# A change to a kernel

A Trainium2 kernel in raw Bass. Each change is traced through the code before it is run; then its result is given, and at the end why.

## The inputs

From the reference program:

~~~python
D_MODEL = 1024
BATCH = 1
SEQ = 512
DEPTH = 2
DEC_BATCH = 8
DEC_SEQ = 8
PAST_LEN = 4096
PAGE_SIZE = 128
N_MIXERS = 2
N_LAYERS_A = (DEPTH + 1) // 2
N_LAYERS_B = DEPTH // 2
PLE_DIM = 256
CONV_W = 4
D_RNN = 1536
N_BLOCKS_A = 6
BLOCK_A = D_RNN // N_BLOCKS_A
LRU_C = 8.0
INNER_M = 2 * D_MODEL
N_HEADS_M = 4
HEAD_DIM_M = INNER_M // N_HEADS_M
QKV_BLOCK = 4
N_QKV_BLOCKS = INNER_M // QKV_BLOCK
CHUNK_M = 64
D_FF = ((8 * D_MODEL + 3 * 256 - 1) // (3 * 256)) * 256
EPS = 1e-6
kernel_name = "hybrid_rglru_mlstm_decoder_step"
~~~

The reference program's inputs, by name, type and shape:

~~~text
x_prompt: float32 [1, 512, 1024]
x_sample: float32 [8, 8, 1024]
state_rglru_conv: float32 [1, 8, 3, 1536]
state_rglru_h: float32 [1, 8, 1536]
state_mlstm_conv: float32 [1, 8, 3, 2048]
state_mlstm_C: float32 [1, 8, 4, 512, 512]
state_mlstm_n: float32 [1, 8, 4, 512]
state_mlstm_m: float32 [1, 8, 4]
p_prompt: float32 [2, 1, 512, 256]
p_sample: float32 [2, 8, 8, 256]
norm_mix: float32 [2, 1024]
norm_ffn: float32 [2, 1024]
norm_final: float32 [1024]
rg_w_in: float32 [1, 1024, 3072]
rg_conv_w: float32 [1, 4, 1536]
rg_conv_b: float32 [1, 1536]
rg_w_r: float32 [1, 6, 256, 256]
rg_b_r: float32 [1, 1536]
rg_w_i: float32 [1, 6, 256, 256]
rg_b_i: float32 [1, 1536]
rg_lambda: float32 [1, 1536]
rg_w_out: float32 [1, 1536, 1024]
ml_w_in: float32 [1, 1024, 4096]
ml_conv_w: float32 [1, 4, 2048]
ml_conv_b: float32 [1, 2048]
ml_w_q: float32 [1, 512, 4, 4]
ml_w_k: float32 [1, 512, 4, 4]
ml_w_v: float32 [1, 512, 4, 4]
ml_w_gates: float32 [1, 6144, 8]
ml_b_gates: float32 [1, 8]
ml_norm: float32 [1, 2048]
ml_w_out: float32 [1, 2048, 1024]
ffn_w_up: float32 [2, 1024, 5632]
ffn_w_down: float32 [2, 2816, 1024]
ple_w_proj: float32 [2, 256, 1024]
ple_w_gate: float32 [2, 1024, 1024]
ple_b_gate: float32 [2, 1024]
~~~

## The kernel

This version passes the check below. Parts that the changes do not touch are left out, as marked.

~~~python
import itertools
from contextlib import ExitStack, contextmanager
import concourse.bass as bass
from concourse import mybir
F32 = mybir.dt.float32
F32R = mybir.dt.float32r
ALU = mybir.AluOpType
ACT = mybir.ActivationFunctionType
ds = bass.ds
P = 128
D_MODEL, SEQ, DEC_B, DEC_S = 1024, 512, 8, 8
N_STOK = DEC_B * DEC_S
GROUP_T = N_STOK // 2
T = SEQ + N_STOK
# ... lines 15 to 18 left out
HEADS, HD = 4, 512
CX, CR, CI, CF = D_MODEL // P, D_RNN // P, INNER // P, D_FF // P
GROUPS = [(0, 8), (8, 8), (16, 6)]
EPS = 1e-6
# ... lines 23 to 30 left out
RING = 4
FIRST = 1
# ... lines 33 to 39 stand in the diff
STATE_JOBS = 4
X_PAIRS_DONE = 6 * CX // 2
# ... lines 42 to 56 left out
def head_order(h):
    tail = [("u2", UNIT_BANKS), ("ds", (1,)), ("pv2", (2,)), ("pv3", (3,)), ("n0", (0,)), ("u3", UNIT_BANKS), ("den", (2,)),
            ("u4", UNIT_BANKS), ("cp0", (3,)), ("hp", (2,)), ("u5", UNIT_BANKS), ("cp1", (1,)), ("u6", UNIT_BANKS), ("cp2", (2,)),
# ... lines 60 to 66 stand in the diff
                       "cp3": (2,), "nt": (1,)}.get(name, banks)) for name, banks in tail]
    return [("qt", UNIT_BANKS), ("qs", (0,)), ("ks", (1,)), ("v0", (2,)), ("v1", (3,)), ("kt", UNIT_BANKS), ("vs", (0, 1)), ("v2", (2,)),
            ("hn", (3,)), ("st", (4, 5)), ("v3", (2,)), ("v4", (3,)), ("sc0", (1,)), ("u0", UNIT_BANKS), ("sc13", (2,)), ("sc2s", (3,)),
            ("u1", UNIT_BANKS), ("r0", (1,)), ("r1", (2,)), ("r2", (3,)), ("r3", (1,)), ("pv0", (2,)), ("pv1", (3,))] + tail
PIECES = [(h - 1 if name == "hn" else h, name, banks) for h in range(HEADS) for name, banks in head_order(h)] + [(HEADS - 1, "hn", (4,))]
BANKS = {(h, name): banks for h, name, banks in PIECES}
DONE = {(h, name): i + 1 for i, (h, name, _) in enumerate(PIECES)}
DIAG_USED = [max(DONE[h, name] for name in ("v4", "qt", "qs", "kt", "ks", "vs")) for h in range(HEADS)]
def at(h, name):
    return BANKS[h, name][0]
FREED = {(h, name, b): sum(b in banks for _, _, banks in PIECES[:i + 1])
# ... lines 78 to 80 left out
class Tally:
    looped = None
    def __init__(self, step=1):
        self.step, self.at, self.k, self.j, self.per = step, 0, 0, None, 0
    def adv(self, n=1):
        if self.j is None:
            assert Tally.looped is None, "a tally that the loop doesn't know"
            self.at += n
        else:
            self.k += n
        return self.now()
    def now(self):
        if self.j is None or not self.per:
            return (self.at + self.k) * self.step
        return self.j * (self.per * self.step) + (self.at + self.k) * self.step
# ... lines 96 to 108 left out
def hybrid_trunk(nc, I, O):
    ctx = ExitStack()
    with ctx:
        def sb_in(stack, name, shape, dt=F32):
            return stack.enter_context(nc.sbuf_tensor(name, shape, dt))
# ... lines 114 to 116 left out
        def sem(name, credit=0):
            s = ctx.enter_context(nc.semaphore(name))
            credits[id(s)] = credit
            return s
# ... lines 121 to 129 left out
        SQUARE_SUM = sb("SQUARE_SUM", [P, 2, T])
        SQUARES = sb("SQUARES", [P, 2, T])
# ... lines 132 to 136 left out
        EPS_COL = sb("EPS_COL", [P, 1])
# ... lines 138 to 157 left out
        def above(stack, name, kb):
# ... lines 159 to 167 stand in the diff
            above(pr, "weightsr", 24 + 36 + 36 + 36)
# ... lines 169 to 188 left out
        with ExitStack() as p0:
# ... lines 190 to 197 left out
            TANH_T = sb_in(p0, "TANH_T", [P, 2, T])
# ... lines 199 to 217 left out
        with ExitStack() as p2:
# ... lines 219 to 228 left out
            K_T = sb_in(p2, "K_T", [P, 4, T])
            Q_T = sb_in(p2, "Q_T", [P, 4, T])
# ... lines 231 to 240 left out
            EXP_ROW = sb_in(p2, "EXP_ROW", [HEADS, T])
# ... lines 242 to 249 left out
        EXP_NEG_M, DEN, SCALE_F = SQUARE_SUM[:, 0, :], SQUARE_SUM[:, 1, :], SQUARES[:, 1, :]
# ... lines 251 to 255 left out
        ROWS_KEPT = nc.dram_tensor("rows_kept", [HEADS, 2 * T + N_STOK], F32).ap()
        def old_w(h):
            return rows_of[h % 2][:, 2, :]
        ps = ctx.enter_context(nc.psum_tensor("ps", [P, 8, 512], F32))
# ... lines 260 to 270 left out
        act_step, dve_step, pool_step = sem("act_step"), sem("dve_step"), sem("pool_step")
# ... lines 272 to 293 left out
        piece_done = sem("piece_done")
        bank_freed = [sem(f"bank{i}_freed") for i in range(8)]
        wbd_ready, sel_ready, v_stack_in, k_stack_in = sem("wbd_ready"), sem("sel_ready"), sem("v_stack_in"), sem("k_stack_in")
# ... lines 297 to 302 stand in the diff
        c_loaded = [sem(f"c_loaded{i}") for i in range(CSLOTS)]
        c_stored = [sem(f"c_stored{i}", 16 * FIRST) for i in range(CSLOTS)]
        sd_ready, h_done = sem("sd_ready"), sem("h_done")
# ... lines 306 to 314 left out
        RB = RSTD[:, :].rearrange("p (h n) -> p h n", h=2).unsqueeze(1).broadcast_to([P, 2, 2, HALF_T])
# ... lines 316 to 324 left out
        def _(sp):
# ... lines 326 to 329 left out
            def slab(src):
# ... lines 331 to 334 left out
                sp.dma_start(W_RAW[:, s], src).then_inc(raw_loaded[s], 16)
# ... lines 336 to 339 left out
            def rg_slab(src, own, dve_own):
# ... lines 341 to 346 left out
                sp.dma_start(W_RAW[:, s], src).then_inc(raw_loaded[s], 16)
# ... lines 348 to 378 left out
            def ffn(layer):
                up, down = I["ffn_w_up"][layer], I["ffn_w_down"][layer]
                for g0, gn in GROUPS:
# ... lines 382 to 385 left out
                    ks = gn // 2
# ... lines 387 to 426 left out
            def store_c(n):
# ... lines 428 to 430 left out
                for bank in (4 + 2 * half, 5 + 2 * half):
                    sp.wait_ge(bank_freed[bank], FREED[h, f"u{u}", bank])
                sp.dma_start(O["ml_C_s"][0, b:b + 2, h, kc * P:kc * P + P, :].rearrange("b p v -> p b v"),
                             C_HALVES[:, slot]).then_inc(c_stored[slot], 16)
            def store_cp(h, half):
                for kc in (2 * half, 2 * half + 1):
                    bank = BANKS[h, f"cp{kc}"][0]
                    sp.wait_ge(bank_freed[bank], FREED[h, f"cp{kc}", bank])
                sp.dma_start(O["ml_C_p"][0, 0, h, 256 * half:256 * half + 256, :].rearrange("(k p) v -> p k v", p=P),
                             C_PROMPT[:, 2 * half:2 * half + 2, :]).then_inc(cp_stored[half], 16)
            def spread_rows(h):
                for name in ("den", "ds"):
                    bank = at(h - 1, name)
                    sp.wait_ge(bank_freed[bank], FREED[h - 1, name, bank])
                sp.wait_ge(piece_done, DONE[h - 1, "ds"])
                sp.dma_start(PROBS[:, 0:SEQ], ROWS_KEPT[h:h + 1, 0:SEQ].broadcast_to([P, SEQ])).then_inc(rows_spread, 16)
                sp.dma_start(EXP_NEG_M[:, 0:SEQ], ROWS_KEPT[h:h + 1, T:T + SEQ].broadcast_to([P, SEQ])).then_inc(rows_spread, 16)
                for k, c0 in enumerate((SEQ, T + SEQ, 2 * T)):
                    sp.dma_start(rows_of[h % 2][:, k, :], ROWS_KEPT[h:h + 1, c0:c0 + N_STOK].broadcast_to([P, N_STOK])).then_inc(rows_spread, 16)
            sp.wait_ge(slab_used, lo_t.now() + DVE_SLABS + 2 * RING)
# ... lines 451 to 453 left out
            sp.dma_start(ROWS_KEPT[:, 0:T], MAX_ROW[:, :]).then_inc(rows_stored, 16)
            sp.dma_start(ROWS_KEPT[:, T:2 * T], EXP_ROW[:, :]).then_inc(rows_stored, 16)
            sp.dma_start(ROWS_KEPT[:, 2 * T:2 * T + N_STOK], OLD_W_ROW[:, :]).then_inc(rows_stored, 16)
            sp.wait_ge(rows_stored, 48)
            for h in range(HEADS):
                for v in range(2 * UNITS):
                    n = 2 * UNITS * h + v
                    if n == HALVES - 2:
                        for slot in RAW_SLOTS:
# ... lines 463 to 509 left out
        def _(pool):
            slabs, step, conv_t, sq_t, misc = Tally(), Tally(), Tally(), Tally(), Tally()
# ... lines 512 to 514 left out
            def split_lo():
# ... lines 516 to 521 left out
                pool.tensor_tensor(W_LO[:, s], W_RAW[:, s], W_HI[:, s].bitcast(F32), ALU.subtract).then_inc(lo_ready, 1)
            def clear_acc():
                pool.memset(SQUARE_SUM[:, :, :], 0.0).then_inc(acc_clear, 1)
            def add_sq():
                pool.wait_ge(sq_ready, sq_t.adv())
                pool.tensor_tensor(SQUARE_SUM[:, :, :], SQUARE_SUM[:, :, :], SQUARES[:, :, :], ALU.add).then_inc(acc_ready, 1)
# ... lines 528 to 530 left out
            pool.wait_ge(pool_step, step.adv())
# ... lines 532 to 540 left out
            pool.memset(EPS_COL[:, :], EPS).then_inc(const_ready, 1)
            pool.wait_ge(const_ready, 1)
            def keep(t, pattern, base, mult):
                pool.affine_select(out=t, in_=t, compare_op=ALU.is_ge, fill=0.0, base=base, pattern=pattern,
                                   channel_multiplier=mult).then_inc(pool_step, 1)
                pool.wait_ge(pool_step, step.adv())
# ... lines 547 to 558 left out
            def rg_pads(c0):
                pool.tensor_copy(
                    XB_PAD[:, :, XB0:XB0 + DEC_B * SEG].rearrange("p m (b t) -> p m b t", b=DEC_B)[:, :, :, 0:TAIL],
                    RG_STATE_IN[:, ds(c0, 2), 0:24].rearrange("p m (b t) -> p m b t", b=DEC_B)).then_inc(pads_ready, 1)
# ... lines 563 to 611 left out
            def ffn(gh=G_HI, gl=G_LO):
                for g, (g0, gn) in enumerate(GROUPS):
# ... lines 614 to 618 left out
                    ks = gn // 2
# ... lines 620 to 642 left out
            def link(ins):
                ins.then_inc(pool_step, 1)
                pool.wait_ge(pool_step, step.adv())
# ... lines 646 to 704 left out
            def v_stack(h):
                for g in range(2):
                    t0 = SEQ + g * GROUP_T
# ... lines 708 to 712 left out
            def key_tokens(h):
                bank = at(h, "ks")
                pool.wait_ge(bank_freed[bank], FREED[h, "ks", bank])
                for g in range(2):
                    t0 = SEQ + g * GROUP_T
# ... lines 718 to 764 left out
        def _(act):
            slabs, step, sq_t, misc, jobs = Tally(), Tally(), Tally(), Tally(), Tally()
# ... lines 767 to 770 left out
            def link(ins):
                ins.then_inc(act_step, 1)
                act.wait_ge(act_step, step.adv())
# ... lines 774 to 786 left out
            def prep(c0, gain, hi, norm=True):
                act.wait_ge(x_ready, xr.adv())
                stand_alone(act)
                for m in range(2):
                    if gain is None:
                        ins = act.activation(hi[:, ds(c0 + m, 1), :], X[:, ds(c0 + m, 1), :], ACT.Copy)
                    else:
                        ins = act.activation(hi[:, ds(c0 + m, 1), :], X[:, ds(c0 + m, 1), :], ACT.Copy,
                                             scale=VECS1[:, ds(gain + c0 + m, 1)])
# ... lines 796 to 802 left out
            def std(s):
                uses[s].adv()
                act.wait_ge(misc_done, misc.adv() + FIRST)
                act.activation(RSTD[:, :].rearrange("p (h n) -> p h n", h=2), ps[:, 4 * s:4 * s + 2, 0:HALF_T], ACT.Sqrt,
                               bias=EPS_COL[:, :], scale=1.0 / D_MODEL).then_inc(psum_freed[s], 1)
# ... lines 808 to 940 left out
            def ffn(last_out, gh):
                for g, (g0, gn) in enumerate(GROUPS):
                    with loop(act, gn // 2, {**split_per(8), jobs: 8, uses[0]: 1, uses[1]: 1, blk: 1}) as j:
# ... lines 944 to 955 left out
                        act.activation(gh[:, ds(2 * j, 2), :], GATED[:, :, :], ACT.Copy).then_inc(y_hi, 1)
                    ks = gn // 2
# ... lines 958 to 968 left out
            def ple(layer, P_HI, P_PROJ, gain, dst, acc0):
                act.wait_ge(misc_done, misc.adv() + FIRST)
                act.activation(P_HI[:, :, 0:SEQ], ps[:, 0:4:2, 0:SEQ], ACT.Copy)
                act.activation(P_HI[:, :, SEQ:T], ps[:, 1:4:2, 0:N_STOK], ACT.Copy).then_inc(pt_hi, 1)
                uses[0].adv()
                for m in range(4):
# ... lines 975 to 978 left out
                    act.activation(pair4(P_PROJ[:, 2 * m:2 * m + 2, :]), psum4(s), ACT.Copy).then_inc(psum_freed[s], 1)
                act.wait_ge(acc_clear, acc0)
                def body(j):
                    for m in range(2):
# ... lines 983 to 988 left out
                        act.wait_ge(x_ready, xr.now())
# ... lines 990 to 994 left out
                        if dst is None:
                            act.wait_ge(x_ready, xr.adv())
                            act.wait_ge(acc_ready, sq_t.adv() - 1)
                            act.activation(SQUARES[:, :, :], X[:, ds(4 * j + 2 * m, 2), :], ACT.Square).then_inc(sq_ready, 1)
# ... lines 999 to 1010 left out
            def ml_pads(n):
                if n:
                    act.wait_ge(conv_done, RG_N + n + FIRST)
                act.activation(XM_PAD[:, :, XB0:XB0 + DEC_B * SEG].rearrange("p m (b t) -> p m b t", b=DEC_B)[:, :, :, 0:TAIL],
                               ML_CONV_IN[:, 2 * n:2 * n + 2, :].rearrange("p m (b t) -> p m b t", b=DEC_B), ACT.Copy).then_inc(pads_ready, 1)
            def value(h, i):
                n, bank = TOKEN_TILES[i][1], at(h, f"v{i}")
                act.wait_ge(piece_done, DONE[h, f"v{i}"])
                act.activation(V_ROWS[0:n, i, :], ps[0:n, bank, :], ACT.Copy).then_inc(bank_freed[bank], 1)
            ml_pads(0)
            for n in range(8):
# ... lines 1022 to 1030 left out
                act.activation(ms, samples[:, :, :, TAIL:SEG], ACT.Copy).then_inc(xm_copied, 1)
                act.activation(ML_CONV_OUT[:, 2 * n:2 * n + 2, 0:24].rearrange("p m (b t) -> p m b t", b=DEC_B), samples[:, :, :, DEC_S:SEG], ACT.Copy)
                act.activation(ML_CONV_OUT[:, 2 * n:2 * n + 2, 24:27], XM_PAD[:, :, XB0 - TAIL:XB0], ACT.Copy).then_inc(tails_out, 1)
# ... lines 1034 to 1043 left out
            def query(h, c):
                bank = BANKS[h, "qt"][c]
                act.wait_ge(piece_done, DONE[h, "qt"])
                act.activation(Q_T[:, c, 0:SEQ], ps[:, bank, :], ACT.Copy).then_inc(bank_freed[bank], 1)
            def sample_columns(h, name, t):
                bank = at(h, name)
                act.wait_ge(piece_done, DONE[h, name])
                act.activation(t[:, :, SEQ:T], ps[:, bank, 0:4 * N_STOK].rearrange("p (c t) -> p c t", c=4), ACT.Copy)\
                    .then_inc(bank_freed[bank], 1)
            def value_stack(h):
                b0 = at(h, "vs")
                act.wait_ge(piece_done, DONE[h, "vs"])
# ... lines 1056 to 1059 left out
            def key_stack(h):
                act.wait_ge(piece_done, DONE[h, "st"])
                act.wait_ge(lo_rows, 1)
                for g, bank in enumerate(BANKS[h, "st"]):
                    ins = act.activation(KW_STACK[:, g, :], ps[:, bank, :], ACT.Copy, scale=LO_ROWS[:, 0:1])
                ins.then_inc(kw_hi, 1)
            def exps_(h):
                act.wait_ge(e_ready, h + 1)
                act.activation(PROBS[:, :], PROBS[:, :], ACT.Exp, scale=-1.0)
                act.activation(own_probs[h % 2], own_probs[h % 2], ACT.Exp, scale=-1.0).then_inc(exp_done, 1)
            def weighted_keys(h):
                for i in range(4):
                    bank = at(h, f"r{i}")
                    act.wait_ge(piece_done, DONE[h, f"r{i}"])
                    act.activation(K_WEIGHTED[:, i, :], ps[:, bank, :], ACT.Copy, scale=KEY_COLS[:, i, h + 4:h + 5])\
                        .then_inc(bank_freed[bank], 1)
            def prompt_values(h, v):
                bank = at(h, f"pv{v}")
                act.wait_ge(piece_done, DONE[h, f"pv{v}"])
                act.activation(XC[:, 4 * h + v, 0:SEQ], ps[:, bank, :], ACT.Copy).then_inc(bank_freed[bank], 1)
            def sample_values(h, g):
                act.wait_ge(piece_done, DONE[h, f"n{g}"])
                act.activation(NUM_ROWS[:, g, :], ps[:, 0, :], ACT.Copy).then_inc(bank_freed[0], 1)
            def squares(h):
                act.wait_ge(bank_freed[at(h, "pv3")], FREED[h, "pv3", at(h, "pv3")])
                act.activation(Q_T[:, :, 0:SEQ], XC[:, 4 * h:4 * h + 4, 0:SEQ], ACT.Square).then_inc(squares_p, 1)
            def prompt_state(h, kc):
                bank = at(h, f"cp{kc}")
                act.wait_ge(piece_done, DONE[h, f"cp{kc}"])
                if h:
                    act.wait_ge(cp_stored[kc // 2], 16 * h)
                act.activation(C_PROMPT[:, kc, :], ps[:, bank, :], ACT.Copy).then_inc(bank_freed[bank], 1)
# ... lines 1092 to 1098 stand in the diff
                act.activation(N_PROMPT[:, h, :], ps[:, bank, 0:4], ACT.Copy).then_inc(bank_freed[bank], 1)
                prompt_state(h, 3)
# ... lines 1101 to 1103 left out
                act.wait_ge(piece_done, DONE[h, "nt"])
                act.activation(XC[:, 4 * h:4 * h + 4, SEQ:T], ps[:, bank, 0:4 * N_STOK].rearrange("p (v t) -> p v t", v=4), ACT.Copy)\
                    .then_inc(bank_freed[bank], 1)
                act.wait_ge(bank_freed[bank], FREED[h, "nt", bank])
                act.activation(N_Q[:, :, :], XC[:, 4 * h:4 * h + 4, SEQ:T], ACT.Square).then_inc(squares_s, 1)
            def gains(m):
# ... lines 1110 to 1115 stand in the diff
            link(act.activation(ABS_F[:, 0:P], IDENT[0:HEADS, :], ACT.Exp))
            act.wait_ge(f_ready, 1)
# ... lines 1118 to 1127 stand in the diff
                t0 = SEQ + g * GROUP_T
                for c in range(4):
                    ins = act.activation(
# ... lines 1131 to 1137 stand in the diff
            link(act.activation(KEY_W_ROW[:, :], KEY_W_ROW[:, :], ACT.Exp))
            for g in range(2):
                ins = act.activation(
                    KEY_W_STACK[:, g, :].rearrange("p (j r t) -> p j r t", j=4, r=4)[:, :, 0:3, :],
# ... lines 1142 to 1147 stand in the diff
                    act.wait_ge(piece_done, DONE[0, "sel2"])
                    act.activation(SAMPLE_ROWS[:, :, :], ps[:, bank, 0:3 * N_STOK].rearrange("p (k t) -> p k t", k=3), ACT.Copy)\
                        .then_inc(bank_freed[bank], 1)
                    value_stack(0)
                    exps_(0)
                    bank = at(0, "sel1")
                    act.wait_ge(piece_done, DONE[0, "sel1"])
                    act.activation(EXP_NEG_M[:, 0:SEQ], ps[:, bank, :], ACT.Copy).then_inc(bank_freed[bank], 1)
                else:
                    query(h, 0)
                    query(h, 1)
                    sample_columns(h, "ks", K_T)
                    sample_columns(h, "qs", Q_T)
                    query(h, 2)
                    query(h, 3)
# ... lines 1163 to 1166 left out
                    key_stack(h)
# ... lines 1168 to 1178 left out
                sample_values(h, 0)
# ... lines 1180 to 1185 stand in the diff
                prompt_state(h, 2)
                sample_values(h, 1)
                sample_end(h)
            for slot in HI_SLOTS:
# ... lines 1190 to 1192 left out
            for g in range(2):
# ... lines 1194 to 1197 left out
                with loop(act, 2, {**split_per(8), jobs: 8, uses[0]: 1, uses[1]: 1, blk: 2}) as j:
                    for m in range(2):
# ... lines 1200 to 1208 left out
                        act.activation(B_HI[:, ds(4 * j + 2 * m, 2), :], GATED[:, :, :], ACT.Copy).then_inc(y_hi, 1)
# ... lines 1210 to 1230 left out
        def _(dve):
            step, misc, jobs, hi_t, blk = Tally(), Tally(), Tally(), Tally(), Tally()
            uses = [Tally(), Tally()]
            ys = Tally()
            def link(ins):
                ins.then_inc(dve_step, 1)
                dve.wait_ge(dve_step, step.adv())
# ... lines 1238 to 1273 left out
            def rstd(s):
                dve.wait_ge(psum_freed[s], uses[s].adv())
                misc.adv()
                dve.reciprocal(RSTD[:, :], RSTD[:, :]).then_inc(std_ready, 1)
# ... lines 1278 to 1288 left out
            for dst, src in ((VECS1[:, :], ps[:, 4, 0:P]), (VECS2[:, 0:120], ps[:, 4, P:P + 120]),
# ... lines 1290 to 1293 left out
                ins.then_inc(dve_step, 1)
                step.adv()
            uses[1].adv()
            dve.wait_ge(dve_step, step.now())
# ... lines 1298 to 1362 left out
            def rg_scan(b):
# ... lines 1364 to 1367 left out
                vp, vs = tight(TANH_T)
# ... lines 1369 to 1415 left out
            def add_to_x(n_slabs, s, c0, ready):
                dve.wait_ge(slab_used, jobs.adv(n_slabs) + 2 * RING)
                xx = pair4(X[:, ds(c0, 2), :])
                dve.tensor_tensor(xx, xx, psum4(s), ALU.add).then_inc(psum_freed[s], 1)
# ... lines 1420 to 1428 left out
            def ffn(hi, lo):
                for g, (g0, gn) in enumerate(GROUPS):
# ... lines 1431 to 1443 left out
                    ks = gn // 2
# ... lines 1445 to 1451 left out
            def ple(layer, P_HI, P_LO, P_PROJ, gain, hi, lo):
# ... lines 1453 to 1462 left out
                with loop(dve, 2, {jobs: 8, uses[0]: 1, uses[1]: 1, hi_t: 0 if hi is None else 2, step: 2,
                                   xf: 2 if hi is None else 0}) as j:
                    for m in range(2):
# ... lines 1466 to 1470 left out
                        dve.tensor_tensor(X[:, ds(c0, 2), :], X[:, ds(c0, 2), :], GATE[:, :, :], ALU.add).then_inc(x_ready, 1)
# ... lines 1472 to 1505 left out
            def k_stack_lo(h):
                dve.wait_ge(kw_hi, h + 1)
                for g, bank in enumerate(BANKS[h, "st"]):
                    k = KW_STACK[:, g, :]
                    dve.tensor_tensor(k, ps[:, bank, :], k.bitcast(F32), ALU.add).then_inc(bank_freed[bank], 1)
            def key(h, c):
                bank = BANKS[h, "kt"][c]
                dve.wait_ge(piece_done, DONE[h, "kt"])
                dve.tensor_copy(K_T[:, c, 0:SEQ], ps[:, bank, :]).then_inc(bank_freed[bank], 1)
# ... lines 1515 to 1517 left out
            link(dve.memset(RUN_MASK[:, :], 1.0))
# ... lines 1519 to 1525 stand in the diff
            pg = ps[:, 2:4, 0:HALF_T]
            dve.wait_ge(wgr_loaded, 16 * 14)
# ... lines 1528 to 1541 stand in the diff
            link(dve.tensor_tensor(A_ROW[:, :], I_ROW[:, :], B_SUM[:, :], ALU.subtract))
            link(dve.tensor_copy(A_START[:, :], A_ROW[:, :]))
            dve.tensor_scalar(A_START[:, 0:1], A_ROW[:, 0:1], 0.0, None, ALU.max)
            link(dve.tensor_tensor(A_START[:, SEQ:T:DEC_S], A_ROW[:, SEQ:T:DEC_S], M_OLD[:, :], ALU.max))
            link(dve.tensor_tensor_scan(MAX_ROW[:, :], RUN_NEG[:, :], A_START[:, :], 0.0, ALU.add, ALU.max))
            link(dve.tensor_tensor(M_ROW[:, :], B_SUM[:, :], MAX_ROW[:, :], ALU.add))
# ... lines 1548 to 1550 left out
            bc8 = lambda t: t.unsqueeze(2).broadcast_to([HEADS, DEC_B, DEC_S])
            dve.tensor_tensor(b8(OLD_W_ROW[:, :]), bc8(M_OLD[:, :]), b8(MAX_ROW[:, SEQ:T]), ALU.subtract)
            dve.tensor_scalar(KEY_W_ROW[:, 0:SEQ], A_ROW[:, 0:SEQ], MAX_ROW[:, SEQ - 1:SEQ], None, ALU.subtract)
# ... lines 1554 to 1569 stand in the diff
                ins.then_inc(h_done, 1)
            def decay_exponents(h):
                if h == 0:
                    bank = at(0, "sel0")
                    dve.wait_ge(piece_done, DONE[0, "sel0"])
                    for i in range(4):
                        ins = dve.tensor_scalar(PROBS[:, PROBS_AT[i]:PROBS_AT[i + 1]], ps[:, bank, i * P:SEQ], KEY_COLS[:, i, h:h + 1], 0.0,
                                                ALU.subtract, ALU.max)
                    ins.then_inc(bank_freed[bank], 1)
                    dve.wait_ge(bank_freed[bank], FREED[h, "sel0", bank])
                    dve.wait_ge(bank_freed[at(0, "sel2")], FREED[h, "sel2", at(0, "sel2")])
                else:
                    dve.wait_ge(rows_spread, 80 * h)
                    for i in (1, 2, 3):
                        ins = dve.tensor_scalar(PROBS[:, PROBS_AT[i]:PROBS_AT[i + 1]], PROBS[:, i * P:SEQ], KEY_COLS[:, i, h:h + 1], 0.0,
                                                ALU.subtract, ALU.max)
                    link(ins)
                    link(dve.tensor_scalar(PROBS[:, 0:SEQ], PROBS[:, 0:SEQ], KEY_COLS[:, 0, h:h + 1], 0.0, ALU.subtract, ALU.max))
                dve.tensor_scalar(own_probs[h % 2], rows_of[h % 2][0:N_STOK, 0, :], KEY_COLS[0:N_STOK, 4, h:h + 1], 0.0, ALU.subtract, ALU.max)\
                    .then_inc(e_ready, 1)
            def old_queries(h):
                bank = at(h, "qs")
                dve.wait_ge(bank_freed[bank], FREED[h, "qs", bank])
                q_old = Q_OLD[:, :, :, 0:DEC_S]
                dve.tensor_tensor(q_old, Q_T[:, :, SEQ:T].rearrange("p k (b t) -> p k b t", b=DEC_B),
                                  old_w(h).rearrange("p (b t) -> p b t", b=DEC_B).unsqueeze(1).broadcast_to([P, 4, DEC_B, DEC_S]), ALU.mult)\
                    .then_inc(q_old_ready, 1)
            def old_sums(h):
                q_old = Q_OLD[:, :, :, 0:DEC_S]
                dve.tensor_tensor(KEY_SEL[:, :, :], SEL_B[:, :].unsqueeze(1).broadcast_to([P, 2, 4]),
# ... lines 1600 to 1604 left out
            def scores(h, name, i, c0):
                bank = at(h, name)
                dve.wait_ge(piece_done, DONE[h, name])
                p = PROBS[:, PROBS_AT[i]:PROBS_AT[i + 1]]
                return dve.tensor_tensor(p, p, ps[:, bank, c0:c0 + SEQ - i * P], ALU.mult)
            def first_scores(h):
                dve.wait_ge(masked, h + 1)
                scores(h, "sc0", 0, 0).then_inc(bank_freed[at(h, "sc0")], 1)
            def more_scores(h):
                scores(h, "sc13", 1, 0)
                scores(h, "sc13", 3, 384).then_inc(bank_freed[at(h, "sc13")], 1)
                scores(h, "sc2s", 2, 0)
                dve.tensor_tensor(own_probs[h % 2], own_probs[h % 2], ps[0:N_STOK, at(h, "sc2s"), 2 * P:2 * P + N_STOK], ALU.mult)\
                    .then_inc(bank_freed[at(h, "sc2s")], 1)
            def update(h, u):
                g, kc = divmod(u, 4)
                dve.wait_ge(piece_done, DONE[h, f"u{u}"])
                for j in range(4):
                    b, slot = 4 * g + j, (2 * UNITS * h + 2 * u + j // 2) % CSLOTS
                    c = C_HALVES[:, slot, j % 2, :]
                    dve.scalar_tensor_tensor(c, c, old_w(h)[:, DEC_S * b + DEC_S - 1:DEC_S * b + DEC_S], ps[:, 4 + j, :], ALU.mult, ALU.add)\
                        .then_inc(bank_freed[4 + j], 1)
            def key_sums(h):
                for i in range(4):
                    bank = at(h, f"r{i}")
                    dve.wait_ge(bank_freed[bank], FREED[h, f"r{i}", bank])
                link(dve.tensor_tensor(SUMS[:, 0:SEQ], K_WEIGHTED[:, 0, :], K_WEIGHTED[:, 1, :], ALU.add))
                link(dve.tensor_tensor(SUMS[:, 0:SEQ], SUMS[:, 0:SEQ], K_WEIGHTED[:, 2, :], ALU.add))
                dve.tensor_tensor(SUMS[:, 0:SEQ], SUMS[:, 0:SEQ], K_WEIGHTED[:, 3, :], ALU.add).then_inc(k_sums, 1)
            def add_squares(h, sq, ready, out):
                dve.wait_ge(ready, h + 1)
                link(dve.tensor_tensor(sq[:, 0], sq[:, 0], sq[:, 1], ALU.add))
                link(dve.tensor_tensor(sq[:, 0], sq[:, 0], sq[:, 2], ALU.add))
                dve.tensor_tensor(sq[:, 0], sq[:, 0], sq[:, 3], ALU.add).then_inc(out, 1)
            def denominators(h):
                bank = at(h, "den")
                dve.wait_ge(piece_done, DONE[h, "den"])
                link(dve.scalar_tensor_tensor(DEN[:, 0:SEQ], ps[:, bank, :], -1.0, EXP_NEG_M[:, 0:SEQ], ALU.mult, ALU.max))
                dve.tensor_tensor(DEN[:, 0:SEQ], ps[:, bank, :], DEN[:, 0:SEQ], ALU.max).then_inc(bank_freed[bank], 1)
                dbank, bank = bank, at(h, "ds")
                dve.wait_ge(piece_done, DONE[h, "ds"])
                link(dve.scalar_tensor_tensor(DEN[:, SEQ:T], ps[:, bank, 0:N_STOK], -1.0, rows_of[h % 2][:, 1, :], ALU.mult, ALU.max))
                dve.tensor_tensor(DEN[:, SEQ:T], ps[:, bank, 0:N_STOK], DEN[:, SEQ:T], ALU.max)
                nt = N_SAMPLES[:, :, h, :].rearrange("p b k -> p k b")
                link(dve.tensor_tensor(nt, nt, old_w(h)[:, DEC_S - 1:N_STOK:DEC_S].unsqueeze(1).broadcast_to([P, 4, DEC_B]), ALU.mult))
# ... lines 1650 to 1659 stand in the diff
            dve.tensor_copy(KEY_WEIGHTS[:, :, :], ps[:, bank, 40:48].rearrange("p (g h) -> p g h", g=2))
            dve.tensor_copy(KEY_COLS[0:N_STOK, 4, :], ps[0:N_STOK, bank, 32:40]).then_inc(bank_freed[bank], 1)
            dve.wait_ge(bank_freed[bank], FREED[0, "cols", bank])
            dve.wait_ge(lo_rows, 1)
            dve.tensor_scalar(V_NEG[:, :, :], KEY_WEIGHTS[:, :, :], LO_ROWS[:, 1:2], None, ALU.mult).then_inc(v_neg, 1)
# ... lines 1665 to 1670 stand in the diff
                    more_scores(0)
# ... lines 1672 to 1674 left out
                else:
                    for c in range(4):
                        key(h, c)
# ... lines 1678 to 1681 left out
                    k_stack_lo(h)
# ... lines 1683 to 1692 left out
                update(h, 3)
# ... lines 1694 to 1702 stand in the diff
                update(h, 6)
# ... lines 1704 to 1756 left out
            dve.reciprocal(RSTD_COLS[0:N_STOK, 4:5], RSTD_COLS[0:N_STOK, 4:5]).then_inc(std_ready, 1)
# ... lines 1758 to 1769 left out
        def _(pe):
# ... lines 1771 to 1853 left out
            def ffn(hi, lo, gh, gl, acc, xn0):
                for g, (g0, gn) in enumerate(GROUPS):
# ... lines 1856 to 1861 left out
                    ks = gn // 2
# ... lines 1863 to 1928 left out
            def projection(h, name):
                if h:
                    pe.wait_ge(wbd_ready, h + 1)
                take(h, f"{name}t")
                for c in range(4):
                    for j in range(4):
                        rows = slice(32 * j, 32 * j + 32)
                        ins = pe.matmul(ps[32 * c:32 * c + 32, UNIT_BANKS[j], :], QKV_DIAG[rows, "qk".index(name), c, rows], XC[rows, 4 * h + c, 0:SEQ],
                                        start=True, stop=True)
                done(h, f"{name}t", ins)
# ... lines 1939 to 1952 left out
            def broadcast(name, row):
                pe.wait_ge(sel_ready, 1)
                take(0, name)
                done(0, name, pe.matmul(ps[:, at(0, name), :], HEAD_SEL[:, :], row[:, 0:SEQ], start=True, stop=True))
# ... lines 1957 to 1978 left out
            def first_scores(h):
                for name in ("qt", "kt"):
                    for bank in BANKS[h, name]:
                        pe.wait_ge(bank_freed[bank], FREED[h, name, bank])
# ... lines 1983 to 1988 left out
            def scores_2s(h):
# ... lines 1990 to 1992 left out
                for name in ("qs", "ks"):
                    pe.wait_ge(bank_freed[at(h, name)], FREED[h, name, at(h, name)])
# ... lines 1995 to 1997 left out
            def unit(h, u):
# ... lines 1999 to 2011 left out
                if u == 0:
                    for name in ("st", "vs"):
                        for bank in BANKS[h, name]:
                            pe.wait_ge(bank_freed[bank], FREED[h, name, bank])
# ... lines 2016 to 2020 left out
            def weighted(h, v, between=None):
                bank = at(h, f"pv{v}")
                if v == 0:
                    for name in ("sc0", "sc13", "sc2s"):
                        pe.wait_ge(bank_freed[at(h, name)], FREED[h, name, at(h, name)])
# ... lines 2026 to 2067 left out
            def state_and_numerators(h):
# ... lines 2069 to 2071 left out
                for v in range(4):
# ... lines 2073 to 2075 left out
                    if v == 0:
                        take(h, "nt")
                        pe.wait_ge(bank_freed[0], FREED[h, "n1", 0])
# ... lines 2079 to 2092 left out
            pe.wait_ge(psum_freed[0], uses[0].now())
            gates(XM, CI, (0, 4, 8), xm_copied)
            pe.wait_ge(psum_freed[1], uses[1].now())
# ... lines 2096 to 2099 left out
            projection(0, "q")
            done(0, "gates", gates(XC, 0, (12,), xc_silu))
            sample_projection(0, "q")
            take(0, "gate_rows")
            pe.wait_ge(gate_sel, 1)
# ... lines 2105 to 2112 stand in the diff
            value_stack(0)
            take(0, "cols")
            pe.wait_ge(rows_ready, 1)
            for i, (t0, n) in enumerate(TOKEN_TILES):
                for k, t in enumerate((A_ROW, KEY_W_ROW)):
                    pe.transpose(ps[0:n, 0, i * 8 + 4 * k:i * 8 + 4 * k + 4], t[:, t0:t0 + n], IDENT[0:4, 0:4])
            for g in range(2):
                ins = pe.transpose(ps[:, 0, 40 + 4 * g:44 + 4 * g], KEY_W_STACK[:, g, :], IDENT[0:4, 0:4])
            done(0, "cols", ins)
            broadcast("sel0", MAX_ROW)
            sample_broadcasts()
            scores_2s(0)
            broadcast("sel1", EXP_ROW)
            for h in range(HEADS):
                if h == 0:
                    unit(0, 0)
                    for i in range(4):
                        key_rows(0, i)
# ... lines 2131 to 2133 left out
                else:
                    projection(h, "q")
# ... lines 2136 to 2139 left out
                    projection(h, "k")
# ... lines 2141 to 2170 left out
            def states():
# ... lines 2172 to 2180 left out
                pe.wait_ge(bank_freed[at(HEADS - 1, "ds")], FREED[HEADS - 1, "ds", at(HEADS - 1, "ds")])
                pe.wait_ge(bank_freed[at(HEADS - 1, "cn")], FREED[HEADS - 1, "cn", at(HEADS - 1, "cn")])
# ... lines 2183 to 2186 left out
            for g in range(2):
                if g:
                    states()
                if g == 0:
                    for b in range(4):
                        pe.wait_ge(bank_freed[b], max(n for (_, _, at), n in FREED.items() if at == b))
                    job(0, 4, chunks(A_HI, A_LO), lambda i: pe.wait_ge(xn_ready, 16 + i + 1))
                    square_sum(HEADS - 1, "hn", HALF_T, N_STOK, N_Q[:, 0, :], sums_s)
                    pe.wait_ge(bank_freed[7], FREED[HEADS - 1, "u7", 7])
# ... lines 2196 to 2231 left out
~~~

## The check

Each version is built for the chip and then run in the instruction-level simulator with its race detector on. The run must end, and the outputs must be finite and agree with the reference within bounds. A version can fail by a data race, a semaphore race, a deadlock, NaN or inf, wrong values, a read of memory that it has not written, or a refusal by the build. The simulator fills memory that was never written with NaN and refuses most reads of bytes that still belong to an earlier tile.

## Change 1, to the kernel above

~~~diff
--- before.py
+++ after.py
@@ -33,7 +33,7 @@
 UNITS = 8
 CSLOTS = 6
 HALVES = 2 * UNITS * HEADS
-RAW_SLOTS, HI_SLOTS, LO_SLOTS = (0, 1), (2, 3), (4, 5)
+HI_SLOTS, LO_SLOTS, RAW_SLOTS = (0, 1), (2, 3), (4, 5)
 STATES_STORED = [16 * (1 + len(range(slot, HALVES, CSLOTS))) for slot in range(CSLOTS)]
 UNIT_BANKS = (4, 5, 6, 7)
 ROWS_LOADED = 16 * 16
@@ -60,7 +60,7 @@
             ("n1", (0,)), ("u7", UNIT_BANKS), ("cn", (3,)), ("cp3", (1,)), ("nt", (3,))]
     if h == 0:
         return [("v0", (4,)), ("v1", (5,)), ("v2", (6,)), ("v3", (7,)), ("v4", (0,)), ("qt", UNIT_BANKS), ("gates", (2, 3)),
-                ("qs", (1,)), ("gate_rows", (2, 3)), ("ks", (0,)), ("kt", UNIT_BANKS), ("sc0", (2,)), ("st", (4, 5)), ("sc13", (3,)),
+                ("qs", (1,)), ("gate_rows", (2, 3)), ("kt", UNIT_BANKS), ("ks", (0,)), ("sc0", (2,)), ("st", (4, 5)), ("sc13", (3,)),
                 ("vs", (6, 7)), ("cols", (0,)), ("sel0", (4,)), ("sel2", (5,)), ("sc2s", (1,)), ("sel1", (0,)), ("u0", UNIT_BANKS),
                 ("r0", (2,)), ("r1", (3,)), ("r2", (1,)), ("r3", (2,)), ("pv0", (3,)), ("u1", UNIT_BANKS), ("pv1", (1,))] \
             + [(name, {"ds": (2,), "pv2": (3,), "pv3": (1,), "den": (3,), "cp0": (1,), "hp": (3,), "cp1": (2,), "cp2": (3,), "cn": (1,),
@@ -159,9 +159,9 @@
             sb_in(stack, name, [P, kb * 256])
         kb36 = [P, CX, T]
         with ExitStack() as pw:
-            W_RAW = sb_in(pw, "W_RAW", [P, 4, 2, 256])
             W_HI = sb_in(pw, "W_HI", [P, 4, 2, 256], F32R)
             W_LO = sb_in(pw, "W_LO", [P, 4, 2, 256], F32R)
+            W_RAW = sb_in(pw, "W_RAW", [P, 4, 2, 256])
         with ExitStack() as pc:
             C_HALVES = sb_in(pc, "C_HALVES", [P, CSLOTS, 2, HD])
         with ExitStack() as pr:
@@ -297,6 +297,7 @@
         q_old_ready, nq_ready, e_ready = sem("q_old_ready"), sem("nq_ready"), sem("e_ready")
         exp_done, masked = sem("exp_done"), sem("masked")
         v_stack_hi, kw_hi, k_sums = sem("v_stack_hi"), sem("kw_hi"), sem("k_sums")
+        den_squared = sem("den_squared")
         v_neg, rows_stored, rows_spread = sem("v_neg"), sem("rows_stored"), sem("rows_spread")
         squares_p, squares_s, sums_p, sums_s = sem("squares_p"), sem("squares_s"), sem("sums_p"), sem("sums_s")
         cp_stored = [sem("cp_stored0"), sem("cp_stored1")]
@@ -1092,7 +1093,12 @@
             def root_mean(h, name, t0, n):
                 bank = at(h, name)
                 act.wait_ge(bank_freed[bank], FREED[h, name, bank])
-                act.activation(SCALE_F[:, t0:t0 + n], SCALE_F[:, t0:t0 + n], ACT.Sqrt, bias=EPS_COL[:, :], scale=1.0 / HD).then_inc(sd_ready, 1)
+                act.activation(SCALE_F[:, t0:t0 + n], SCALE_F[:, t0:t0 + n], ACT.Sqrt).then_inc(sd_ready, 1)
+            def square_denominators(h):
+                for name in ("den", "ds"):
+                    bank = at(h, name)
+                    act.wait_ge(bank_freed[bank], FREED[h, name, bank])
+                act.activation(SCALE_F, DEN, ACT.Square, scale=EPS ** 0.5).then_inc(den_squared, 1)
             def sample_end(h):
                 bank = at(h, "cn")
                 act.wait_ge(piece_done, DONE[h, "cn"])
@@ -1110,6 +1116,8 @@
                 for c in range(2 * m, 2 * m + 2):
                     ins = act.activation(A_HI[:, c, :], X[:, c, :], ACT.Copy, scale=VECS1[:, G_MIX + 8 + c:G_MIX + 9 + c])
                 ins.then_inc(xn_hi, 1)
+            query(0, 0)
+            query(0, 1)
             act.wait_ge(piece_done, DONE[0, "gates"])
             for hf in range(2):
                 act.activation(SUMS[:, hf * HALF_T:hf * HALF_T + HALF_T], ps[:, 2 + hf, 0:HALF_T], ACT.Copy).then_inc(bank_freed[2 + hf], 1)
@@ -1118,10 +1126,8 @@
             link(act.activation(ABS_F[:, :], F_ROW[:, :], ACT.Abs))
             link(act.activation(ABS_F[:, :], ABS_F[:, :], ACT.Exp, scale=-1.0))
             act.activation(ABS_F[:, :], ABS_F[:, :], ACT.Ln, bias=1.0).then_inc(ln_ready, 1)
-            act.wait_ge(piece_done, DONE[0, "kt"])
-            bank = BANKS[0, "kt"][3]
-            act.activation(K_T[:, 3, 0:SEQ], ps[:, bank, :], ACT.Copy).then_inc(bank_freed[bank], 1)
             sample_columns(0, "ks", K_T)
+            sample_columns(0, "qs", Q_T)
             bank = at(0, "ks")
             act.wait_ge(bank_freed[bank], FREED[0, "ks", bank])
             for g in range(2):
@@ -1131,7 +1137,6 @@
                         K_TOKENS[:, g, c, :].rearrange("p (j r t) -> p j r t", j=4, r=4),
                         K_T[:, c, t0:t0 + GROUP_T].rearrange("p (j t) -> p j t", j=4).unsqueeze(2).broadcast_to([P, 4, 4, DEC_S]), ACT.Copy)
             ins.then_inc(k_stack_in, 1)
-            key_stack(0)
             act.wait_ge(t1_ready, 1)
             act.activation(EXP_ROW[:, :], M_ROW[:, :], ACT.Exp, scale=-1.0)
             act.activation(OLD_W_ROW[:, :], OLD_W_ROW[:, :], ACT.Exp)
@@ -1142,6 +1147,7 @@
                     KEY_W_ROW[:, SEQ + g * GROUP_T:SEQ + g * GROUP_T + GROUP_T].rearrange("p (j t) -> p j t", j=4)
                     .unsqueeze(2).broadcast_to([HEADS, 4, 3, DEC_S]), ACT.Copy)
             ins.then_inc(rows_ready, 1)
+            key_stack(0)
             for h in range(HEADS):
                 if h == 0:
                     bank = at(0, "sel2")
@@ -1180,6 +1186,7 @@
                 squares(h)
                 if h == HEADS - 1:
                     gains(3)
+                square_denominators(h)
                 prompt_state(h, 0)
                 prompt_state(h, 1)
                 root_mean(h, "hp", 0, SEQ)
@@ -1519,7 +1526,7 @@
             dve.memset(RUN_MASK[:, 0:1], 0.0)
             link(dve.memset(RUN_MASK[:, SEQ:T:DEC_S], 0.0))
             dve.tensor_scalar(RUN_NEG[:, :], RUN_MASK[:, :], 1.0, -NEG, ALU.subtract, ALU.mult)
-            for c in range(4):
+            for c in range(2, 4):
                 bank = BANKS[0, "qt"][c]
                 dve.wait_ge(piece_done, DONE[0, "qt"])
                 dve.tensor_copy(Q_T[:, c, 0:SEQ], ps[:, bank, :]).then_inc(bank_freed[bank], 1)
@@ -1528,14 +1535,11 @@
             dve.wait_ge(piece_done, DONE[0, "gate_rows"])
             link(dve.tensor_copy(F_ROW[:, :].rearrange("p (h n) -> p h n", h=2), pg[32:36]))
             dve.tensor_scalar(F_ROW[:, :], F_ROW[:, :], GATE_BIAS[:, 1:2], None, ALU.add).then_inc(f_ready, 1)
+            for c in range(4):
+                key(0, c)
             dve.tensor_scalar(I_ROW[:, :].rearrange("p (h n) -> p h n", h=2), pg[0:4], GATE_BIAS[:, 0:1], None, ALU.add).then_inc(bank_freed[2], 1)
             dve.wait_ge(bank_freed[2], FREED[0, "gate_rows", 2])
             dve.nop().then_inc(bank_freed[3], 1)
-            for c in range(3):
-                key(0, c)
-            bank = at(0, "qs")
-            dve.wait_ge(piece_done, DONE[0, "qs"])
-            dve.tensor_copy(Q_T[:, :, SEQ:T], ps[:, bank, 0:4 * N_STOK].rearrange("p (c t) -> p c t", c=4)).then_inc(bank_freed[bank], 1)
             dve.wait_ge(ln_ready, 1)
             link(dve.scalar_tensor_tensor(LOG_F[:, :], F_ROW[:, :], 0.0, ABS_F[:, :], ALU.min, ALU.subtract))
             link(dve.tensor_tensor_scan(B_SUM[:, :], RUN_MASK[:, :], LOG_F[:, :], 0.0, ALU.mult, ALU.add))
@@ -1554,16 +1558,16 @@
             dve.tensor_tensor(b8(KEY_W_ROW[:, SEQ:T]), b8(A_ROW[:, SEQ:T]), bc8(MAX_ROW[:, SEQ + DEC_S - 1:T:DEC_S]),
                               ALU.subtract).then_inc(t1_ready, 1)
             dve.tensor_scalar(HEAD_SEL[:, :], ONES[0:HEADS, :], IDENT[0:HEADS, 0:1], None, ALU.mult).then_inc(sel_ready, 1)
-            k_stack_lo(0)
             def square_mean(h, name, c0, t0, n):
                 bank = at(h, name)
                 dve.wait_ge(piece_done, DONE[h, name])
-                dve.tensor_tensor(SCALE_F[:, t0:t0 + n], SCALE_F[:, t0:t0 + n], ps[:, bank, c0:c0 + n], ALU.mult).then_inc(bank_freed[bank], 1)
+                dve.wait_ge(den_squared, h + 1)
+                scale = SCALE_F[:, t0:t0 + n]
+                dve.scalar_tensor_tensor(scale, ps[:, bank, c0:c0 + n], 1.0 / HD, scale, ALU.mult, ALU.add).then_inc(bank_freed[bank], 1)
             def normalise(h, t0, n, rooted):
                 dve.wait_ge(sd_ready, rooted)
                 scale = SCALE_F[:, t0:t0 + n]
                 link(dve.reciprocal(scale, scale))
-                link(dve.tensor_tensor(scale, scale, DEN[:, t0:t0 + n], ALU.mult))
                 for c in range(4 * h, 4 * h + 4):
                     ins = dve.scalar_tensor_tensor(XC[:, c, t0:t0 + n], XC[:, c, t0:t0 + n], VECS2[:, C_MN + c:C_MN + c + 1], scale,
                                                    ALU.mult, ALU.mult)
@@ -1650,10 +1654,6 @@
                 dve.tensor_tensor(nt, nt, ps[:, bank, N_STOK:N_STOK + 32].rearrange("p (k b) -> p k b", k=4), ALU.add).then_inc(bank_freed[bank], 1)
                 dve.wait_ge(bank_freed[bank], FREED[h, "ds", bank])
                 dve.wait_ge(bank_freed[dbank], FREED[h, "den", dbank])
-            def inverses():
-                link(dve.reciprocal(DEN, DEN))
-                dve.tensor_tensor(SCALE_F, DEN, DEN, ALU.mult).then_inc(dve_step, 1)
-                step.adv()
             bank = at(0, "cols")
             dve.wait_ge(piece_done, DONE[0, "cols"])
             dve.tensor_copy(KEY_COLS[:, 0:4, :], ps[:, bank, 0:32].rearrange("p (i g) -> p i g", g=8))
@@ -1665,6 +1665,7 @@
             for h in range(HEADS):
                 if h == 0:
                     decay_exponents(0)
+                    k_stack_lo(0)
                     v_stack_lo(0)
                     old_queries(0)
                     first_scores(0)
@@ -1694,9 +1695,7 @@
                 add_squares(h, Q_T[:, :, 0:SEQ], squares_p, sums_p)
                 denominators(h)
                 update(h, 4)
-                inverses()
                 update(h, 5)
-                dve.wait_ge(dve_step, step.now())
                 square_mean(h, "hp", 0, 0, SEQ)
                 if h == HEADS - 1:
                     xn_lo(2, G_MIX + 8, A_HI, A_LO)
@@ -2105,8 +2104,8 @@
             for hf in range(2):
                 ins = pe.matmul(ps[0:36, 2 + hf, 0:HALF_T], GATE_SEL[:, :], SUMS[:, hf * HALF_T:hf * HALF_T + HALF_T], start=True, stop=True)
             done(0, "gate_rows", ins)
+            projection(0, "k")
             sample_projection(0, "k")
-            projection(0, "k")
             first_scores(0)
             sample_key_rows(0)
             scores_13(0)
~~~

### Trace

1. Hunks in order.
 - Slot tuples: HI becomes (0, 1), LO (2, 3), RAW (4, 5) of `C_HALVES`.
 - `head_order(0)`: "kt" (banks 4-7) now precedes "ks" (bank 0).
 - Allocation order: `W_HI`, `W_LO`, `W_RAW`.
 - New semaphore `den_squared`.
 - `root_mean` drops bias and scale; new `square_denominators` writes `SCALE_F` from `DEN` on ACT.
 - ACT start: `query(0, 0)` and `query(0, 1)` added, the copy of `K_T` column 3 removed, `sample_columns(0, "qs", Q_T)` added, `key_stack(0)` moved behind `rows_ready`.
 - ACT head loop: `square_denominators(h)` before `prompt_state(h, 0)`.
 - DVE start: query copies only for c = 2, 3; four `key(0, c)` after `f_ready`; the "qs" copy removed; `k_stack_lo(0)` removed from behind `sel_ready`.
 - DVE: `square_mean` becomes multiply-add; `normalise` loses the multiply by `DEN`; `inverses` goes.
 - DVE head loop: `k_stack_lo(0)` after `decay_exponents(0)`.
 - PE: `projection(0, "k")` before `sample_projection(0, "k")`.

2. Slots. Each W buffer is 4·2·256·4 = 8192 bytes per partition; one `C_HALVES` slot is 2·512·4 = 4096. So, in the new order, HI covers slots 0 and 1, LO 2 and 3, RAW 4 and 5, as the tuples say. HALVES is 2·8·4 = 64. Halves 58 and 59 are the last in slots 4 and 5, 60 and 61 in 0 and 1, 62 and 63 in 2 and 3. At `n == HALVES - 2`, n = 62, the sync engine handles `RAW_SLOTS`, whose last halves are 58 and 59, both earlier. `STATES_STORED` for slot 4 is 16·(1 + 10) = 176, which counts the initial credit of 16. The tuples and layout agree; the question closes there. Total space is unchanged.

3. Order of pieces. PE issues q, gates, "qs", "gate_rows", "kt", "ks", "sc0", "st", "sc13", "vs", "cols", "sel0". The new list has the same order, so `DONE` agrees with issue. Only "kt" and "ks" swapped, and they share no bank, so every `FREED` count is as before.

4. Query copies. ACT frees banks 4 and 5 and DVE frees 6 and 7, one increment each after "qt". Could `projection(0, "k")` wait for frees behind its own result? ACT's two queries wait only on "qt", and DVE's two stand before its "gate_rows" wait. All four frees precede any need for "kt".

5. DVE keys. After `f_ready`, four `key(0, c)` wait for `DONE[0, "kt"]`. PE reaches "kt" straight after "gate_rows", before anything needing bank 2. Then `I_ROW` is written from `pg` and `bank_freed[2]` rises; `pg` holds banks 2 and 3 until then. "sc0" is the next user of bank 2 and comes after "kt". No cycle. All four keys free one bank each, replacing the removed ACT copy.

6. ACT's "qs". It now increments `bank_freed[1]`; `old_queries` on DVE has `dve.wait_ge(bank_freed[bank], FREED[h, "qs", bank])`, and `scores_2s` waits likewise. The removed DVE copy therefore has a replacement signal.

7. ACT's `key_stack(0)`. It now waits behind `t1_ready` and the `rows_ready` work. DVE produces `t1_ready` from `ln_ready`, with no wait on `kw_hi` before it now. PE does "st" after `k_stack_in`, which ACT raises before the `t1_ready` wait. So `kw_hi` can reach 1. This half of the move closes.

8. DVE's `k_stack_lo(0)`. Who frees "st"? `key_stack` reads banks 4 and 5 with plain activations; its only increment is `ins.then_inc(kw_hi, 1)`. The freeing line is in `k_stack_lo`: `dve.tensor_tensor(k, ps[:, bank, :], k.bitcast(F32), ALU.add).then_inc(bank_freed[bank], 1)`. Bank 4 in head 0 serves v0, qt, kt, st, then sel0, so `FREED[0, "st", 4]` is 4 and `FREED[0, "sel0", 4]` is 5. The first three increments come from the value copy, `query(0, 0)` and `key(0, 0)`. The fourth can come only from `k_stack_lo(0)`.

9. What stands ahead of that fourth increment? The new DVE order is "cols" copies, `v_neg`, then `decay_exponents(0)` followed by `k_stack_lo(0)`. The former begins `dve.wait_ge(piece_done, DONE[0, "sel0"])`. DVE's queue is strict FIFO according to the Trainium skill (PSUM page), so `k_stack_lo(0)` cannot run before that wait is met.

10. What does "sel0" need? PE runs `broadcast("sel0", MAX_ROW)`: wait for `sel_ready`, `take(0, name)`, then a matmul with `start=True` into `ps[:, at(0, name), :]`, bank 4. `sel_ready` has been raised. The body of `take` is left out, but it is the only call between the `sel_ready` wait and the matmul, and its arguments identify the piece and hence the banks; the frees counted in `FREED` have no other guard here. With the guard, PE waits for `bank_freed[4]` to reach 4 while it stands at 3.

11. The circle: PE waits in `take(0, "sel0")` for the free of "st"; that free is in `k_stack_lo(0)`; DVE waits in `decay_exponents(0)` for "sel0"; "sel0" is PE's next result. Can ACT break it? Its loop waits for `DONE[0, "sel2"]`, which is later still on PE. Pool has no PSUM access, and `update(0, 0)`, which also increments `bank_freed[4]`, stands behind on DVE. Nothing else supplies the increment. In the version before, `k_stack_lo(0)` stood ahead of the "cols" wait, so the free preceded "sel0".

12. Had `take` no bank wait, the matmul would overwrite bank 4 while `key_stack` and `k_stack_lo` still need "st": a race. That alternative is weaker, since the bank counters exist to guard reuse.

13. Denominator rewrite. `square_denominators` gives EPS·DEN² in `SCALE_F`; `square_mean` adds square sum/512; square root and reciprocal give 1/√(mean + EPS·DEN²). That equals the old DEN⁻¹/√(mean·DEN⁻² + EPS), so dropping the last multiply is right. `square_mean` waits for `den_squared` at h + 1, and ACT waits for DVE's frees of both "den" and "ds", placed after both `DEN` ranges are written. The new operands are SBUF tensors and one PSUM input, legal on both engines. For the next head, DVE writes `DEN` behind its own `den_squared` wait. Nothing fails there.

14. Weighing. The slots, reordered projections and algebra hold. The moved `k_stack_lo(0)` closes a wait cycle in head 0, on every schedule, before any output is stored from that head. The forecast is a deadlock, with a PSUM race as the distant alternative should `take` guard nothing.

Verdict before the run: it deadlocks (chance of passing: 3 in 100).

### Result

The version deadlocked.

~~~text
DeadlockException: Deadlock detected!
simulate(): machine quiescent with 54 timeline(s) still parked — deadlock:
  core 0 I-13242: parked on SemWait { wait: SyncWait { sync_type: semaphore, id: 171, ant_name: Some("bank4_freed"), wait_mode: sem_ge_imm, wait_value: Some(4), wait_reg: None }, receive_overhead_ns: 29 }
  core 0 I-2754: parked on SemWait { wait: SyncWait { sync_type: semaphore, id: 182, ant_name: Some("exp_done"), wait_mode: sem_ge_imm, wait_value: Some(1), wait_reg: None }, receive_overhead_ns: 35 }
[cut]
~~~

## Trying a fix

Steps 8 to 11 found this fault: `bank4_freed` is held short of the 4 that `take(0, "sel0")` likely asks, because `k_stack_lo(0)` follows `decay_exponents(0)`. The `exp_done` waiter is downstream. The free must precede the "sel0" wait; the later `key_stack(0)` can stay. The message is cut.

~~~diff
--- before.py
+++ after.py
@@ -1665,6 +1665,6 @@
             for h in range(HEADS):
                 if h == 0:
+                    k_stack_lo(0)
                     decay_exponents(0)
-                    k_stack_lo(0)
                     v_stack_lo(0)
                     old_queries(0)
~~~

`k_stack_lo(0)` needs only `kw_hi`, which ACT raises after "st", `lo_rows` and the `rows_ready` work, none of which needs "sel0". Banks 4 and 5 are then freed before "sel0" and "sel2" are awaited. Per-bank counts and memory totals stay the same. The remaining risk is a fault the deadlock hid: a race on `SCALE_F`, now written by ACT, or a value error in the rewritten denominators. The printed waits appear to cover both. Chance of passing: 87 in 100.

The patched version passed the check.

The pass confirms that freeing "st" ahead of the "sel0" wait ends the deadlock; the patched version was not run on a chip. The patch cures the fault and gives up only the place of `k_stack_lo(0)` behind `decay_exponents(0)`. Another bank for "sel0" alone would not have been enough: `decay_exponents(0)` also waits for the free of "sel2", whose bank 5 "st" holds as well. The bank wait in `take` was a guess, marked likely. No hunk was tested alone.

## Why change 1 failed

A wait on a bank's count cannot be met while the increment it lacks stands behind a wait for the piece that the first wait holds back. The rule comes from the code's bank counts and from the PSUM page of the Trainium skill, where VectorE's queue is strict FIFO. Before the change, `k_stack_lo(0)` followed the `sel_ready` increment, ahead of the "cols" wait. A chip would hang too, a cause that the skill's debugging page names.

The trace in hindsight. The forecast was right. Steps 8 to 11 decided it, and their counts hold. Step 10 inferred the bank wait from `take`, whose body is left out; the wait that the message names bears it out and removes the race alternative in step 12. Step 7 placed "st" after `k_stack_in` on PE although the body of `sample_key_rows` is left out; the patched version, which keeps `key_stack(0)` behind `rows_ready`, ran to the end. Step 13 cleared the denominator rewrite, which the failing run never reached; the patched version keeps it and its outputs agree with the reference within the bounds.

To carry over. When an instruction that frees a PSUM bank moves later on its engine, check that no wait now ahead of it needs a piece that must itself wait for that free, or a piece that is issued behind such a one.
